# A change to a kernel

A Trainium2 kernel in Tile. Each change is traced through the code before it is run; then its result is given, and at the end why.

## The inputs

From the reference program:

~~~python
D_MODEL = 1024
BATCH = 1
SEQ = 512
DEPTH = 1
N_MEM = 256
NSA_WIDTH = D_MODEL // 2
HG_WIDTH = D_MODEL - NSA_WIDTH
NSA_HEAD_DIM = 64
NSA_HEADS = NSA_WIDTH // NSA_HEAD_DIM
NSA_KV_GROUPS = 2
NSA_HPG = NSA_HEADS // NSA_KV_GROUPS
CMP_BLOCK = 32
CMP_STRIDE = 16
CMP_HIDDEN = 256
SEL_BLOCK = 64
SEL_TOP_N = 16
WINDOW = 512
Q_BLOCK = 128
FORCE_BONUS = 1.0e4
HG_KEY_DIM = 128
HG_VAL_DIM = 128
HG_HEADS = HG_WIDTH // HG_VAL_DIM
HG_CHUNK = 64
XA_HEADS = 4
XA_HEAD_DIM = D_MODEL // XA_HEADS
MOE_GROUPS = 4
MOE_EXPERTS_PER_GROUP = 8
MOE_N_EXPERTS = MOE_GROUPS * MOE_EXPERTS_PER_GROUP
MOE_TOP_K = 2
MOE_D_FF = 512
MOE_BLOCK = 128
DEEPNORM_ALPHA = (2.0 * DEPTH) ** 0.25
DEEPNORM_BETA = (8.0 * DEPTH) ** -0.25
LN_EPS = 1e-5
RMS_EPS = 1e-6
NEG_INF = -1e30
NSA_Q_COLS = NSA_HEADS * NSA_HEAD_DIM
NSA_KV_COLS = NSA_KV_GROUPS * NSA_HEAD_DIM
NSA_GATE_COLS = NSA_HEADS * 3
HG_QF_COLS = HG_HEADS * HG_KEY_DIM
HG_IV_COLS = HG_HEADS * HG_VAL_DIM
~~~

The reference program's inputs, by name, type and shape:

~~~text
x: float32 [1, 512, 1024]
mem: float32 [1, 256, 1024]
w_in: float32 [1, 1024, 3352]
cmp_pe_k: float32 [1, 32, 64]
cmp_pe_v: float32 [1, 32, 64]
cmp_w1_k: float32 [1, 2048, 256]
cmp_w2_k: float32 [1, 256, 64]
cmp_w1_v: float32 [1, 2048, 256]
cmp_w2_v: float32 [1, 256, 64]
nsa_norm_g: float32 [1, 512]
hg_lb_logits: float32 [2, 512]
hg_norm_g: float32 [1, 128]
w_out: float32 [1, 1024, 1024]
ln1_g: float32 [1, 1024]
ln1_b: float32 [1, 1024]
xa_wq: float32 [1, 1024, 1024]
xa_wk: float32 [1, 1024, 1024]
xa_wv: float32 [1, 1024, 1024]
xa_wo: float32 [1, 1024, 1024]
ln2_g: float32 [1, 1024]
ln2_b: float32 [1, 1024]
moe_w_group: float32 [1, 1024, 4]
moe_b_group: float32 [1, 4]
moe_w_expert: float32 [1, 1024, 32]
moe_b_expert: float32 [1, 32]
moe_w_gate: float32 [1, 32, 1024, 512]
moe_w_up: float32 [1, 32, 1024, 512]
moe_w_down: float32 [1, 32, 512, 1024]
ln3_g: float32 [1, 1024]
ln3_b: float32 [1, 1024]
~~~

## The kernel

This version passes the check below. Parts that the changes do not touch are left out, as marked.

~~~python
from contextlib import ExitStack
from itertools import zip_longest
import numpy as np
import concourse.bacc as bacc
import concourse.bass as bass
import concourse.tile as tile
from concourse import mybir
from concourse.bass_utils import run_bass_kernel_spmd
F32 = mybir.dt.float32
F32R = mybir.dt.float32r
BF16 = mybir.dt.bfloat16
I32 = mybir.dt.int32
U8 = mybir.dt.uint8
AF = mybir.ActivationFunctionType
OP = mybir.AluOpType
AX = mybir.AxisListType
P = 128
S = 512
D = 1024
NT = S // P
KD = D // P
NEG = -1e30
ALPHA = 2.0 ** 0.25
LN_EPS = 1e-5
RMS_EPS = 1e-6
NE = 32
SLOTS = 2 * S
FF = 512
RING_A, RING_B, RING_C = 7, 12, 1
EARLY, FILLS = 5, (1, 1, 1, 2)
NOWHERE = 65536.0
FITS = "an expert has at most 512 tokens"
def body(ctx, tc, A, out):
    nc = tc.nc
    V, SC, PO, PE, SP = nc.vector, nc.scalar, nc.gpsimd, nc.tensor, nc.sync
    const = ctx.enter_context(tc.tile_pool(name="const", bufs=1))
    lnp = ctx.enter_context(tc.tile_pool(name="lnp", bufs=4))
    cP = ctx.enter_context(ExitStack())
    psum = cP.enter_context(tc.tile_pool(name="psum", bufs=1, space=bass.MemoryType.PSUM))
    cA = ctx.enter_context(ExitStack())
    cna = cA.enter_context(tc.tile_pool(name="cna", bufs=1))
    soft = cA.enter_context(tc.tile_pool(name="soft", bufs=2))
    strm = cA.enter_context(tc.tile_pool(name="strm", bufs=3))
    one = cA.enter_context(tc.tile_pool(name="one", bufs=1))
    res = cA.enter_context(tc.tile_pool(name="res", bufs=1))
    cR = ctx.enter_context(ExitStack())
    two = cR.enter_context(tc.tile_pool(name="two", bufs=1, side="right"))
    def slot(tag, name, shape, dt=F32):
        pool = res if tag[0] == "x" else one if tag[0] == "r" else two
        return pool.tile([P] + list(shape), dt, name=name, tag=tag)
    BANKS = {"ps": 4, "pj": 2, "ph": 2}
    turn = [0]
    def bank(name, tag=None):
        if tag is None:
            tag = ("ps", "pj", "ps", "ph", "ps", "pj", "ps", "ph")[turn[0] % 8]
            turn[0] += 1
        return psum.tile([P, 512], F32, name=name, tag=tag, bufs=BANKS[tag])
    def f(ap):
        return ap.bitcast(F32)
    def mm(o, l, r, start, stop):
        PE.matmul(o, l, r, start=start, stop=stop, skip_group_check=True)
    def mm3(o, lh, ll, rh, rl, start, stop):
        mm(o, lh, rh, start, False)
        mm(o, lh, rl, False, False)
        mm(o, ll, rh, False, stop)
    def parts(hi, lo, src, scale=None):
        if scale is None:
            SC.copy(hi, src)
            V.tensor_tensor(lo, src, f(hi), OP.subtract)
        else:
            SC.activation(hi, src, AF.Copy, scale=scale)
            V.scalar_tensor_tensor(lo, src, scale, f(hi), op0=OP.mult, op1=OP.subtract)
    SC.preload_act_table_set("natural_log_exp_and_others")
    xn = [slot(f"r{a}", f"xn{a}", [2, D]) for a in range(2)]
    for i in range(NT):
        (SP if i % 2 == 0 else SC).dma_start(xn[i // 2][:, i % 2, :], A["x"][0, i * P:(i + 1) * P, :])
    jmp = soft.tile([P, P], F32, name="jmp", tag="Pt")
    PO.iota(jmp, pattern=[[1, P]], base=0, channel_multiplier=-1, allow_small_or_imprecise_dtypes=True)
    ident = const.tile([P, P], F32, name="ident")
    V.tensor_scalar(ident, jmp, 0.0, None, op0=OP.is_equal)
    identb = cna.tile([P, P], BF16, name="identb")
    V.tensor_scalar(identb, jmp, 0.0, None, op0=OP.is_equal)
    maskb = cna.tile([P, P], BF16, name="maskb")
    V.tensor_scalar(maskb, jmp, 0.0, NEG, op0=OP.is_gt, op1=OP.mult)
    before = const.tile([P, P], BF16, name="before")
    V.tensor_scalar(before, jmp, 0.0, None, op0=OP.is_gt)
    ones = cna.tile([P, P], F32, name="ones")
    PO.memset(ones, 1.0)
    epsr = const.tile([P, 2], F32, name="epsr")
    PO.memset(epsr[:, 0:1], RMS_EPS)
    PO.memset(epsr[:, 1:2], LN_EPS)
    sm = soft.tile([48, P], F32, name="sm", tag="Pt")
    PO.memset(sm, 0.0)
    SP.dma_start(sm[0:8, :], A["hg_lb_logits"].rearrange("r (h k) -> (r h) k", k=P))
    SP.dma_start(sm[8:12, :], A["nsa_norm_g"].rearrange("o (c p) -> (o c) p", p=P))
    SP.dma_start(sm[12:13, :], A["hg_norm_g"])
    SP.dma_start(sm[16:32, :], A["cmp_pe_k"][0].rearrange("(j r) d -> j (r d)", r=2))
    SP.dma_start(sm[32:48, :], A["cmp_pe_v"][0].rearrange("(j r) d -> j (r d)", r=2))
    win = A["w_in"][0]
    def stream(todo, look=2, place={}, halves=None, in_order=0, on_dve=0):
        halves = halves or [(n, a) for n in range(len(todo)) for a in range(2)]
        raws = {}
        for n in range(len(halves) + look):
            if n < len(halves):
                t, a = halves[n]
                w = sum(s.shape[1] for s in todo[t])
                raw = cna.tile([P, 4, w], F32, name="raw", tag="raw", bufs=3)
# ... lines 108 to 112 left out
            if n >= look:
# ... lines 114 to 116 left out
                else:
                    hl = strm.tile([P, 2, 4, raw.shape[2]], F32R, name="hl", tag="hl", bufs=3)
# ... lines 119 to 123 left out
    def proj_parts(ws, rhs, outs):
        for a in range(2):
            w = next(ws)
            for c, o in enumerate(outs):
                cs = slice(c * P, (c + 1) * P)
                for k in range(4):
                    n = 4 * a + k
                    mm3(o, w[:, 0, k, cs], w[:, 1, k, cs], rhs(0, n), rhs(1, n), n == 0, n == KD - 1)
                yield
    def proj_T(ws, rhs, outs):
        for _ in proj_parts(ws, rhs, outs):
            pass
    def proj_N(ws, lhs, outs, ends=None):
        for a in range(2):
            w = next(ws)
            for i, o in enumerate(outs):
                for k in range(4):
                    n = 4 * a + k
                    mm3(o, lhs(0, n, i), lhs(1, n, i), w[:, 0, k, :], w[:, 1, k, :], n == 0 and i % 2 == 0, n == KD - 1)
                if a == 1 and ends:
                    ends(i)
    def halves_of_banks(name, n, tag=None):
        bs = [bank(name, tag) for _ in range(n // 2)]
        return bs, [bs[i // 2][:, (i % 2) * 256:(i % 2) * 256 + 256] for i in range(n)]
    def cols(c, n):
        return win[:, c:c + n]
    c0 = 1304
    CF, CQ, CI, CG = c0 + 512, c0, c0 + 1024, c0 + 1536
# ... lines 152 to 157 left out
    for i in range(NT):
        for a in range(2):
            ps = bank("pst")
            for k in range(4):
                PE.transpose(ps[:, k * P:(k + 1) * P], xn[i // 2][:, i % 2, (4 * a + k) * P:(4 * a + k + 1) * P], ident)
            ts = slice(i * P, (i + 1) * P)
            parts(xT[0][a][:, :, ts], xT[1][a][:, :, ts], ps.rearrange("p (k t) -> p k t", t=P))
    def x_rhs(r, n):
        return xT[r][n // 4][:, n % 4, :]
    def x_lhs(r, n, i):
        return xT[r][n // 4][:, n % 4, i * P:(i + 1) * P]
    CT = slot("r3", "CT", [2, 2, S])
    pk = [bank("psc") for _ in range(2)]
# ... lines 171 to 176 left out
    KK = [slot(f"k{s}", f"KK{s}", [2, 2, S], F32R) for s in range(2)]
# ... lines 178 to 187 left out
    smT = cna.tile([P, 48], F32, name="smT")
# ... lines 189 to 191 left out
    lbt = cna.tile([P, 4, 4], F32, name="lbt")
# ... lines 193 to 199 left out
    lb = cna.tile([P, 2, 4], F32, name="lb")
    V.tensor_tensor(lb[:, 0, :], lbt[:, 1, :], lbt[:, 3, :], OP.mult)
    V.tensor_scalar(lb[:, 1, :], lb[:, 0, :], -1.0, 1.0, op0=OP.mult, op1=OP.add)
    lm = cna.tile([P, 8, P], U8, name="lm")
    xor = soft.tile([P, 2, P], I32, name="xor", tag="PT", bufs=3)
# ... lines 205 to 207 left out
    xf = soft.tile([P, 2, P], F32, name="xf", tag="PT", bufs=3)
# ... lines 209 to 215 left out
    QS = [slot(f"q{a}", f"QS{a}", [4, S], F32R) for a in range(2)]
# ... lines 217 to 229 left out
    VN = slot("r5", "VN", [2, NT * 256])
    CMs = VN[:, 1].rearrange("p (a c) -> p a c", a=2)
    VN = VN[:, 0].rearrange("p (i c) -> p i c", c=256)
# ... lines 233 to 238 left out
    gT = soft.tile([24, S], F32, name="gT", tag="Pt")
# ... lines 240 to 243 left out
    G = cna.tile([P, NT, 24], F32, name="G")
# ... lines 245 to 271 left out
    hid = soft.tile([P, 2, 256], F32, name="hid", tag="PT", bufs=3)
# ... lines 273 to 283 left out
    for c in range(2):
        PE.transpose(ps[:, c * P:(c + 1) * P], hid[:, c * P:(c + 1) * P], ident)
    hT = spare[:, 256:512].rearrange("p (c t) -> p c t", t=P)
    V.tensor_copy(hT, ps[:, 0:256].rearrange("p (c t) -> p c t", t=P))
    hv = spare[:, 512:1024].rearrange("p (g c r n) -> p g c r n", g=2, c=2, n=32)
    for g in range(2):
        V.tensor_copy(hv[:, g], hT[:, :, 64 + 32 * g:96 + 32 * g].unsqueeze(2).to_broadcast([P, 2, 4, 32]))
    ps = bank("pskc", "ph")
    for c in range(2):
        mm(ps[:, 0:64], w2[0][:, c, :], hT[:, c, 0:64], c == 0, c == 1)
    KC = slot("r2", "KC", [2, 8, P], F32R)
    PO.memset(f(KC), 0.0)
# ... lines 296 to 299 left out
    VC = cna.tile([P, 2, 2, P], F32, name="VC")
# ... lines 301 to 313 left out
    CC = slot("r3", "CC", [2, 2, S])
# ... lines 315 to 321 left out
    for i in range(NT):
# ... lines 323 to 326 left out
        st = soft.tile([P, 3, 8], F32, name="sct")
# ... lines 328 to 344 left out
    ON = slot("x1", "ON", [4, S])
    def nsa_pair(hp, fill=None):
        g = hp // 2
        oT = bank("oT", "ps")
        PTs = {}
        for b in range(2):
            for r in range(2):
                h = 2 * hp + r
                Pt = soft.tile([P, 1280], F32, name="Pt")
                st = soft.tile([P, 3, 4], F32, name="st")
# ... lines 355 to 373 left out
                PT = soft.tile([P, 1280], F32, name="PT", bufs=3)
# ... lines 375 to 387 left out
            for j in range(NT):
                for r in range(2):
                    n = (NT - j) * P
                    mm(oT[r * 64:(r + 1) * 64, j * P:S], VN[:, j, b * P + g * 64:b * P + g * 64 + 64],
                       PTs[r][:, offt[j]:offt[j] + n], b == 0 and j == 0, False)
        mm(oT, VC[:, g, hp % 2, :], PcT[:, g, :], False, True)
        SC.copy(ON[:, hp, :], oT)
    Q0 = slot("x0", "Q0", [4, S])
    F_ = slot("r0", "F", [4, S])
    K_ = slot("r1", "K", [4, S])
    def hgrn_f():
        for c in range(2):
            pf = [bank("psf", "pj") for _ in range(2)]
            proj_T(ws, x_rhs, pf)
            hs = slice(2 * c, 2 * c + 2)
            for n in range(2):
                V.tensor_scalar(K_[:, 2 * c + n, :], pf[n], -43.0, None, op0=OP.max)
            SC.activation(K_[:, hs], K_[:, hs], AF.Exp, scale=-1.0)
            SC.activation(K_[:, hs], K_[:, hs], AF.Ln, bias=1.0)
            SC.activation(K_[:, hs], K_[:, hs], AF.Exp, scale=-1.0)
            for n in range(2):
                h = 2 * c + n
# ... lines 410 to 412 left out
    def hgrn_q():
        for c in range(2):
            pf = [bank("psq", "pj") for _ in range(2)]
            proj_T(ws, x_rhs, pf)
            for n in range(2):
                SC.copy(Q0[:, 2 * c + n], pf[n])
    HI = slot("r4", "HI", [NT, 512])
    def hgrn_i():
        for c in range(2):
            bs, os_ = halves_of_banks("psi", NT, "pj")
            proj_N(ws, x_lhs, os_)
            for n in range(2):
                SC.copy(HI[:, 2 * n:2 * n + 2, c * 256:(c + 1) * 256], bs[n].rearrange("p (i c) -> p i c", c=256))
    KL = K_
    OH = Q0
    def hgrn_head(h):
        ATT = cna.tile([P, 1280], F32, name="ATT", bufs=2)
        AD = ATT[:, 0:S].rearrange("p (a t) -> p a t", t=P)
        PO.memset(AD, 0.0)
        def level_out(n, lhs, rhs):
            ps = bank("psl", "ph")
            for a in range(4):
                ts = slice(a * P, (a + 1) * P)
                mm(ps[:, ts], lhs[:, ts], rhs[:, ts], a == 0, a == 3)
            V.copy_predicated(AD, lm[:, n, :].unsqueeze(1).to_broadcast([P, 4, P]),
                              ps.rearrange("p (a t) -> p a t", t=P))
        qu, kl, cm = QU[:, h], KL[:, h], F_[:, h]
        CM = CMs[:, h % 2]
# ... lines 441 to 454 left out
        QK = soft.tile([P, 3, P], F32, name="QK", tag="Pt")
# ... lines 456 to 476 left out
    QU = slot("r2", "QU", [4, S])
    def nsa(hp):
        for _ in nsa_pair(hp):
            pass
    def hgrn(*heads):
        for _ in zip_longest(*[hgrn_head(h) for h in heads]):
            pass
# ... lines 484 to 491 left out
    HG = slot("q0", "HG", [4, S])
    SG = slot("t3", "SG", [4, S])
    def gates():
        for c in range(2):
            pf = [bank("psgt", "pj") for _ in range(2)]
            yield from proj_parts(ws, x_rhs, pf)
            for n in range(2):
                V.tensor_copy(HG[:, 2 * c + n, :], pf[n])
# ... lines 500 to 503 left out
    def rms(rr, pr, n):
        SC.activation(rr, pr, AF.Ln, scale=1.0 / n, bias=epsr[:, 0:1])
        SC.activation(rr, rr, AF.Exp, scale=-0.5)
    SQ = slot("r1", "SQ", [4, S])
    RR = slot("r4", "RR", [4, S])
# ... lines 509 to 514 left out
    HH, HL, NH = (slot(f"t{r}", f"mix{r}", [4, S], F32R) for r in range(3))
    NL = slot("q1", "NL", [4, S], F32R)
    def wcols(nm):
        return [[A[nm][0][:, c * 256:(c + 1) * 256]] for c in range(4)]
    def gated():
        for h in range(0, 4, 2):
            hs = slice(h, h + 2)
            V.tensor_scalar(SG[:, hs], HG[:, hs], -43.0, None, op0=OP.max)
            SC.activation(SG[:, hs], SG[:, hs], AF.Exp, scale=-1.0)
            SC.activation(SG[:, hs], SG[:, hs], AF.Ln, bias=1.0)
            SC.activation(SG[:, hs], SG[:, hs], AF.Exp, scale=-1.0)
            V.tensor_tensor(SG[:, hs], SG[:, hs], HG[:, hs], OP.mult)
            V.tensor_tensor(OH[:, hs], OH[:, hs], SG[:, hs], OP.mult)
            SC.copy(HH[:, hs], OH[:, hs])
            V.tensor_tensor(HL[:, hs], OH[:, hs], f(HH[:, hs]), OP.subtract)
    wo_ = stream(wcols("w_out"), halves=[(0, 1), (1, 1), (0, 0), (1, 0), (2, 1), (2, 0), (3, 1), (3, 0)])
    om = {}
    def out_half(c, hi, lo, first, ends=None):
        w = next(wo_)
        if first:
            om[c] = halves_of_banks("psm", NT, ("pj", "ph", None, None)[c])[1]
        for i, o in enumerate(om[c]):
            ts = slice(i * P, (i + 1) * P)
            for k in range(4):
                mm3(o, hi[:, k, ts], lo[:, k, ts], w[:, 0, k, :], w[:, 1, k, :], first and k == 0 and i % 2 == 0,
                    not first and k == 3)
            if ends:
                ends(i)
            yield
    def fills():
        n = 0
        for _ in fill:
            n += 1
            yield
        gated()
        for _ in ws:
            pass
        for c in range(2):
            yield from out_half(c, HH, HL, True)
    fl = fills()
    def steps():
        for n in FILLS:
            for _ in range(n):
                next(fl)
            yield
# ... lines 560 to 564 left out
    for c in range(4):
        sq = soft.tile([P, S], F32, name="sq", tag="PT", bufs=3)
# ... lines 567 to 571 left out
    rr = soft.tile([P, S], F32, name="rr", tag="PT", bufs=3)
# ... lines 573 to 577 left out
    def bcast_rows(t, names):
        for n, nm in enumerate(names):
            SP.dma_start(t[:, n, :], A[nm].to_broadcast([P, D]))
        return t
    stats = {}
    def statistics(xs, i, c, key, n):
        if (key, i) not in stats:
            stats[key, i] = lnp.tile([P, 4, 6], F32, name="bst")[:, 0:n, :]
        V.bn_stats(stats[key, i][:, c, :], xs)
    def residual(xs, ps, i, c, key):
        V.scalar_tensor_tensor(xs, xs, ALPHA, ps, op0=OP.mult, op1=OP.add)
        statistics(xs, i, c, key, 4)
    def moments(i, key):
        ag = lnp.tile([P, 4], F32, name="bag")
        mean, rs = ag[:, 0:1], ag[:, 2:3]
        V.bn_aggr(ag[:, 0:2], stats[key, i].rearrange("p a b -> p (a b)"))
        V.tensor_scalar(mean, mean, -1.0, None, op0=OP.mult)
        SC.activation(rs, ag[:, 1:2], AF.Ln, bias=epsr[:, 1:2])
        SC.activation(rs, rs, AF.Exp, scale=-0.5)
        return mean, rs
    def normalise(xt, mean, rs, gb):
        V.scalar_tensor_tensor(xt, xt, mean, gb[:, 0, :], op0=OP.add, op1=OP.mult)
        V.scalar_tensor_tensor(xt, xt, rs, gb[:, 1, :], op0=OP.mult, op1=OP.add)
# ... lines 601 to 604 left out
    def tok(x, i):
        return x[i // 2][:, i % 2, :]
    for c, half in ((0, 0), (1, 0), (2, 1), (2, 0), (3, 1), (3, 0)):
        cs = slice(c * 256, (c + 1) * 256)
# ... lines 609 to 616 left out
    for m in range(2):
        SP.dma_start(mn[:, m, :], A["mem"][0, m * P:(m + 1) * P, :])
    mT = [slot(f"r{4 + r}", f"mT{r}", [KD, 256], F32R) for r in range(2)]
    for m in range(2):
        for a in range(2):
            ps = bank("psmt")
            for k in range(4):
                PE.transpose(ps[:, k * P:(k + 1) * P], mn[:, m, (4 * a + k) * P:(4 * a + k + 1) * P], ident)
            ks, ts = slice(4 * a, 4 * a + 4), slice(m * P, (m + 1) * P)
            parts(mT[0][:, ks, ts], mT[1][:, ks, ts], ps.rearrange("p (k t) -> p k t", t=P))
    XV = [slot(f"r{r}", f"XV{r}", [2, D], F32R) for r in range(2)]
    ws = stream(wcols("xa_wv") + wcols("xa_wk") + wcols("xa_wq"))
# ... lines 629 to 634 left out
    for i in range(NT):
        for a in range(2):
            ps = bank("pst")
            for k in range(4):
                PE.transpose(ps[:, k * P:(k + 1) * P], tok(x1, i)[:, (4 * a + k) * P:(4 * a + k + 1) * P], ident)
            ts = slice(i * P, (i + 1) * P)
            parts(x1T[0][a][:, :, ts], x1T[1][a][:, :, ts], ps.rearrange("p (k t) -> p k t", t=P))
    XK = [slot(f"k{r}", f"XK{r}", [KD, 256], F32R) for r in range(2)]
    for c in range(4):
# ... lines 644 to 647 left out
    XO = []
    for h in range(4):
        XQ = slot(f"q{h % 2}", "XQ", [2, 2, S], F32R)
# ... lines 651 to 654 left out
        Px = soft.tile([P, 1280], F32, name="Px", tag="Pt")[:, 0:1024].rearrange("p (i m) -> p i m", m=256)
        st = soft.tile([P, 3, 4], F32, name="st")
        for i in range(NT):
            ps = bank("psxs", "ps")
            for kk in range(2):
                n = 2 * h + kk
                ts = slice(i * P, (i + 1) * P)
                mm3(ps[:, 0:256], XQ[:, 0, kk, ts], XQ[:, 1, kk, ts], XK[0][:, n, :], XK[1][:, n, :], kk == 0, kk == 1)
            V.tensor_reduce(st[:, 0, i:i + 1], ps[:, 0:256], AX.X, OP.max, negate=True)
            SC.activation(Px[:, i, :], ps[:, 0:256], AF.Exp, bias=st[:, 0, i:i + 1], accum_out=st[:, 1, i:i + 1])
        V.reciprocal(st[:, 2, :], st[:, 1, :])
        V.tensor_tensor(Px, Px, st[:, 2, :].unsqueeze(2).to_broadcast([P, NT, 256]), OP.mult)
        PXT = [soft.tile([P, 1280], F32R, name=f"PXT{r}", tag="PT", bufs=3)[:, 0:1024].rearrange("p (m t) -> p m t", t=S)
# ... lines 668 to 686 left out
    W = {}
    ringA = ctx.enter_context(tc.tile_pool(name="ringA", bufs=1, side="right", reuse_waits="tile"))
    ring = [(ringA, n) for n in range(RING_A)]
    cT = ctx.enter_context(ExitStack())
    rt = cT.enter_context(tc.tile_pool(name="rt", bufs=1, side="right", reuse_waits="tile"))
    cL = ctx.enter_context(ExitStack())
    late = cL.enter_context(tc.tile_pool(name="late", bufs=1, side="right", reuse_waits="tile"))
    sent = [0]
    def next_place(shape, name):
        pool, place = ring.pop(0)
        ring.append((pool, place))
        sent[0] += 1
        return pool.tile([P] + shape, F32, name=name, tag=f"w{place}")
    def pump(n=6):
        for e, kind, hf in wsrc[sent[0]:sent[0] + n]:
            t = next_place([2, D] if kind == "d" else [4, FF], f"w{kind}")
            if kind == "d":
                src = A["moe_w_down"][0, e, hf * 256:(hf + 1) * 256, :]
            else:
                src = A["moe_w_gate" if kind == "g" else "moe_w_up"][0, e, hf * 512:(hf + 1) * 512, :]
            SP.dma_start(t, src.rearrange("(p k) c -> p k c", p=P))
            W[e, kind, hf] = t
    def more(ctx, name, places):
        pool = ctx.enter_context(tc.tile_pool(name=name, bufs=1, reuse_waits="tile"))
        ring[:0] = [(pool, len(ring) + n) for n in range(places)]
        pump(places)
    scratch = late.tile([P, 1012], F32, name="scratch")
# ... lines 714 to 719 left out
    gbt = late.tile([P, 4, P], F32, name="gbt", tag="x2T", bufs=2)[0:16, 0, :]
# ... lines 721 to 734 left out
    onesb = rt.tile([P, P], BF16, name="onesb")
# ... lines 736 to 740 left out
    def o_lhs(r, n, i):
        return XO[n // 2][:, r, n % 2, i * P:(i + 1) * P]
    for c in range(2):
        bs, os_ = halves_of_banks("psm", NT)
# ... lines 745 to 747 left out
    for _ in ws:
        pass
    pump(RING_A)
    x2d = ctx.enter_context(tc.tile_pool(name="x2d", bufs=1, space=bass.MemoryType.DRAM)).tile([S, D], F32, name="x2d")
    pslg = bank("pslg", "ph")
    def logits(i, a):
        xt = late.tile([P, 4, P], F32, name="x2T", bufs=2)
        ps = bank("psxt", "pj")
        for k in range(4):
            PE.transpose(ps[:, k * P:(k + 1) * P], tok(x2, i)[:, (4 * a + k) * P:(4 * a + k + 1) * P], ident)
        SC.copy(xt, ps.rearrange("p (k t) -> p k t", t=P))
        for k in range(4):
            mm(pslg[:, i * 36:i * 36 + 36], xt[:, k, :], wr[:, 4 * a + k, :], a == 0 and i == 0 and k == 0, a == 1 and k == 3)
    for i in range(NT):
        logits(i, 0)
    for i in range(NT):
        ps = bank("psm", "ps")
        for c in range(2):
            for k in range(KD):
                w = w4[2 * c + k // 4]
                mm3(ps[:, c * 256:(c + 1) * 256], o_lhs(0, k, i), o_lhs(1, k, i), w[:, 0, k % 4, :], w[:, 1, k % 4, :],
                    c == 0 and k == 0, c == 1 and k == KD - 1)
        for c in range(2):
            residual(tok(x2, i)[:, (2 + c) * 256:(3 + c) * 256], ps[:, c * 256:(c + 1) * 256], i, 2 + c, 2)
# ... lines 772 to 783 left out
class Router:
    def __init__(self, nc, pool, scratch):
        self.nc = nc
        used = [0]
        def t(n, shape, dt=F32):
            return pool.tile([P] + shape, dt, name=n, bufs=1)
        def s(n):
            used[0] += n
            return scratch[:, used[0] - n:used[0]]
        self.io = s(32)
        nc.gpsimd.iota(self.io, pattern=[[1, 32]], base=0, channel_multiplier=0, allow_small_or_imprecise_dtypes=True)
        self.ion = {}
        for n in (4, 32):
            self.ion[n] = s(n)
            nc.vector.tensor_scalar(self.ion[n], self.io[:, 0:n], -float(n), None, op0=OP.add)
        self.ohg = s(4 * NT).rearrange("p (i n) -> p i n", n=4)
        self.em, self.tmp = (s(32 * NT).rearrange("p (i n) -> p i n", n=32) for _ in range(2))
        self.idx = s(NT)
        self.lg = t("lg", [NT, 36])
        self.oh = t("oh", [2, NT, 32])
        self.asg = t("asg", [NT, 32], BF16)
        self.gm, self.m1, self.m2 = (t(n, [NT]) for n in ("gm", "m1", "m2"))
    def __call__(self, i0, i1):
        V, s, k = self.nc.vector, slice(i0, i1), i1 - i0
        def bc(ap, n):
            return ap[:, s].unsqueeze(2).to_broadcast([P, k, n])
        def row(ap, n):
            return ap.unsqueeze(1).to_broadcast([P, k, n])
        def first(vals, mx, n, oh):
            t = self.tmp[:, s, 0:n]
            V.tensor_tensor(t, vals, bc(mx, n), OP.is_equal)
            V.scalar_tensor_tensor(t, t, -float(n), row(self.io[:, 0:n], n), op0=OP.mult, op1=OP.add)
            V.tensor_reduce(self.idx[:, s], t, AX.X, OP.min)
            V.tensor_tensor(oh[:, s], row(self.ion[n], n), bc(self.idx, n), OP.is_equal)
        gl, el, em = self.lg[:, s, 0:4], self.lg[:, s, 4:36], self.em[:, s]
        V.tensor_reduce(self.gm[:, s], gl, AX.X, OP.max)
# ... lines 820 to 823 left out
        V.tensor_reduce(self.m1[:, s], em, AX.X, OP.max)
        oh1, oh2 = self.oh[:, 0], self.oh[:, 1]
        first(em, self.m1, 32, oh1)
        V.scalar_tensor_tensor(em, oh1[:, s], 3.0 * NEG, em, op0=OP.mult, op1=OP.add)
# ... lines 828 to 830 left out
def moe(ctx, tc, A, out, x2, x2d, env):
    nc = tc.nc
    V, SC, PO, PE, SP = nc.vector, nc.scalar, nc.gpsimd, nc.tensor, nc.sync
    bank, ident, before, onesb, f = (env[k] for k in ("bank", "ident", "before", "onesb", "f"))
    tok, mm, pump, W, route, epsr = (env[k] for k in ("tok", "mm", "pump", "W", "route", "epsr"))
    env["more"](ctx, "ringB", RING_B)
    mc = ctx.enter_context(tc.tile_pool(name="mc", bufs=1, reuse_waits="tile"))
    regs = mc.tile([1, NE], I32, name="regs")
    weight = mc.tile([P, 2, NT], F32, name="weight")
    first_x, first_y = (mc.tile([P, NE // 2], I32, name=f"first_{n}") for n in "xy")
    later_x, later_y = (mc.tile([P, 4, NE], I32, name=f"later_{n}") for n in "xy")
    ms = ctx.enter_context(tc.tile_pool(name="ms", bufs=1, reuse_waits="tile"))
    cG = ExitStack()
    gp = cG.enter_context(tc.tile_pool(name="gp", bufs=1, reuse_waits="tile"))
    def iota(name, shape, pattern, multiplier, dt=F32, base=0):
        t = gp.tile([P] + shape, dt, name=name)
        PO.iota(t, pattern=pattern, base=base, channel_multiplier=multiplier, allow_small_or_imprecise_dtypes=True)
        return t
    J = 2 * NT
    sl = iota("sl", [64], [[1, 64]], 0)
    sl2 = iota("sl2", [512], [[1, 512]], 0, base=64)
    own = iota("own", [1], [[0, 1]], 1)
    own2 = iota("own2", [4], [[P, 4]], 1, base=64)
    tid = gp.tile([P, J, 2], BF16, name="tid")
    PO.iota(tid[:, :, 0], pattern=[[0, J]], base=0, channel_multiplier=1, allow_small_or_imprecise_dtypes=True)
    PO.iota(tid[:, :, 1], pattern=[[P, J]], base=0, channel_multiplier=0, allow_small_or_imprecise_dtypes=True)
    V.tensor_scalar(own[64:P], own[64:P], -64.0, None, op0=OP.add)
    oh, asg = route.oh, route.asg
    ohp = oh.rearrange("p n i e -> p (n i) e")
    psr = bank("psr", "ph")
    for i in range(NT):
        o = psr[:, i * 32:(i + 1) * 32]
        for j in range(i):
            mm(o, onesb, asg[:, j, :], False, False)
        mm(o, before, asg[:, i, :], i == 0, False)
    for j in range(NT):
        mm(psr[:, 128:160], onesb, asg[:, j, :], False, j == NT - 1)
    pairs = gp.tile([P, J, 2, NE], BF16, name="pairs")
    V.tensor_tensor(pairs, ohp.unsqueeze(2).to_broadcast([P, J, 2, NE]), tid.unsqueeze(3).to_broadcast([P, J, 2, NE]), OP.mult)
    pos = gp.tile([P, 2, NT, 32], F32, name="pos")
    d = gp.tile([P, J], F32, name="d")
    V.tensor_tensor(pos, oh, psr[:, 0:128].rearrange("p (i e) -> p i e", e=32).unsqueeze(1).to_broadcast([P, 2, NT, 32]), OP.mult)
    V.tensor_reduce(d, pos.rearrange("p n i e -> p (n i) e"), AX.X, OP.add)
    at = gp.tile([P, J, 64], BF16, name="at")
    V.tensor_tensor(at, sl.unsqueeze(1).to_broadcast([P, J, 64]), d.unsqueeze(2).to_broadcast([P, J, 64]), OP.is_equal)
    ps = bank("psid", "ph")
    for j in range(J):
        for q in range(2):
            mm(ps[q * 64:q * 64 + 64, 0:32], at[:, j], pairs[:, j, :, q:NE:2], j == 0, j == J - 1)
    cnt = gp.tile([P, NE], F32, name="cnt")
    V.tensor_copy(cnt, psr[:, 128:160])
    def numbers_of(lo, hi, none, x, y, shape, name):
        t = gp.tile([P] + shape, F32, name=f"{name}t")
        h = gp.tile([P] + shape, F32, name=f"{name}h")
        V.tensor_scalar(h, hi, float(S), -float(S), op0=OP.is_ge, op1=OP.mult)
        V.tensor_tensor(t, none, lo, OP.add)
        V.tensor_tensor(t, t, hi, OP.add)
        V.tensor_tensor(x, t, h, OP.add)
        V.tensor_copy(y, t)
    none = gp.tile([P, NE // 2], F32, name="none")
    for q in range(2):
        r = slice(q * 64, q * 64 + 64)
        V.tensor_scalar(none[r], cnt[r, q:NE:2], own[r], NOWHERE, op0=OP.is_le, op1=OP.mult)
    numbers_of(ps[:, 0:16], ps[:, 16:32], none, first_x, first_y, [NE // 2], "f")
    steps = iota("steps", [5], [[P, 5]], 0, base=-64)
    V.memset(steps[:, 0:1], 128.0)
    nb = gp.tile([1, NE, 5], F32, name="nb")
    V.tensor_tensor(nb, cnt[0:1].unsqueeze(2).to_broadcast([1, NE, 5]), steps[0:1].unsqueeze(1).to_broadcast([1, NE, 5]), OP.is_gt)
    nbs = gp.tile([1, NE], F32, name="nbs")
    V.tensor_reduce(nbs, nb, AX.X, OP.add)
    V.tensor_copy(regs, nbs)
    def mark_later_slots():
        marks = []
        for n, tag in ((4, "ox"), (2, "oh"), (2, "oT")):
            t = ms.tile([P, n, 512], BF16, name="marks", tag=tag)
            for k in range(n):
                V.tensor_scalar(t[:, k], sl2, d[:, len(marks):len(marks) + 1], None, op0=OP.is_equal)
                marks.append(t[:, k])
        return marks
    def later_slots(marks):
        ps = bank("psl", "o")
        for j in range(J):
            for c in range(4):
                mm(ps[:, c * 64:c * 64 + 64], marks[j][:, c * P:(c + 1) * P], pairs[:, j].rearrange("p v e -> p (v e)"),
                   j == 0 and c == 0, j == J - 1)
        ps = ps[:, 0:256].rearrange("p (c v e) -> p c v e", v=2, e=NE)
        none = gp.tile([P, 4, NE], F32, name="none2")
        for c in range(4):
            V.tensor_scalar(none[:, c], cnt, own2[:, c:c + 1], NOWHERE, op0=OP.is_le, op1=OP.mult)
        numbers_of(ps[:, :, 0], ps[:, :, 1], none, later_x, later_y, [4, NE], "l")
    def bc(ap, n):
        return ap.unsqueeze(2).to_broadcast([P, NT, n])
    def weights_of_tokens():
        gs, gw, ex = (gp.tile([P, NT], F32, name=f"r{n}") for n in range(3))
        w1, w2 = weight[:, 0], weight[:, 1]
        gl = route.lg[:, :, 0:4]
        V.tensor_tensor(gl, gl, bc(route.gm, 4), OP.subtract)
        SC.activation(gl, gl, AF.Exp)
        V.tensor_reduce(gs, gl, AX.X, OP.add)
        V.reciprocal(gw, gs)
        V.tensor_tensor(ex, route.m2, route.m1, OP.subtract)
        SC.activation(ex, ex, AF.Exp)
        V.tensor_scalar(w1, ex, 1.0, None, op0=OP.add)
        V.reciprocal(w1, w1)
        V.tensor_tensor(w1, w1, gw, OP.mult)
        V.tensor_tensor(w2, w1, ex, OP.mult)
    weights_of_tokens()
    env["cP"].close()
    banks = ctx.enter_context(tc.tile_pool(name="banks", bufs=1, space=bass.MemoryType.PSUM, reuse_waits="tile"))
    def bank(name, tag):
        return banks.tile([P, 512], F32, name=name, tag=tag)
    yd = ctx.enter_context(tc.tile_pool(name="yd", bufs=1, space=bass.MemoryType.DRAM)).tile([2 * S, D], F32, name="yd")
    scattered = []
    def scatter(Y, idx):
        t = PO.indirect_dma_start(out=yd, out_offset=bass.IndirectOffsetOnAxis(ap=idx, axis=0), in_=Y, in_offset=None,
                                  bounds_check=2 * S - 1, oob_is_err=False)
        for o in scattered:
            tc.declare_no_dep(t.ins, o, reason="rows of other slots")
        scattered.append(t.ins)
    def fetch(rows, idx):
        PO.indirect_dma_start(out=rows, out_offset=None, in_=x2d, in_offset=bass.IndirectOffsetOnAxis(ap=idx, axis=0),
                              bounds_check=S - 1, oob_is_err=False)
    def turned(xT, rows, copies, tags):
        for a in range(2):
            ps = bank("psgt", tags[a])
            for k in range(4):
                PE.transpose(ps[:, k * P:(k + 1) * P], rows[:, a * 512 + k:(a + 1) * 512:4], ident)
            copies[a](xT[:, 4 * a:4 * a + 4, :], ps.rearrange("p (k t) -> p k t", t=P))
    def gate_up(ps, x, e, steps):
        for k in steps:
            for q in range(2):
                mm(ps[q * 64:q * 64 + 64, :], x[:, k, :], W[e, "ug"[q], k // 4][:, k % 4, :], k == 0, k == KD - 1)
    def hidden(ps, hs):
        SC.activation(hs, ps[64:128, :], AF.Silu)
        V.tensor_tensor(hs, hs, ps[0:64, :], OP.mult)
    def turn(hs, hT):
        pt = bank("psht", "h")
        for c in range(4):
            PE.transpose(pt[:, c * 64:(c + 1) * 64], hs[:, c // 2 * 256 + c % 2:(c // 2 + 1) * 256:2], ident[0:64, 0:64])
        V.tensor_copy(hT, pt[:, 0:256])
    def down(ps, hT, e, Y):
        for c in range(4):
            for q in range(2):
                mm(ps[q * 64:q * 64 + 64, :], hT[:, c * 64:(c + 1) * 64],
                   W[e, "d", c // 2][:, c % 2, q * 512:q * 512 + 512], c == 0, c == 3)
        for q in range(2):
            SC.copy(Y[:, q * 512:q * 512 + 512], ps[q * 64:q * 64 + 64, :])
    class Expert:
        def __init__(self, e):
            self.e, self.c, self.r = e, e // 2, slice(e % 2 * 64, e % 2 * 64 + 64)
            self.x = xT[self.c][:, :, self.r]
            if e % 2 == 0:
                Ys[self.c] = ms.tile([P, D], F32, name="Y", bufs=2)
        def gate_up(self, steps):
            if steps[0] == 0:
                self.ps = bank("psgu", f"g{self.e % 2}")
            gate_up(self.ps, self.x, self.e, steps)
            if steps[-1] == KD - 1:
                hidden(self.ps, hs)
        def turn(self):
            turn(hs, hT)
        def down(self):
            down(bank("psy", f"y{self.e % 2}"), hT, self.e, Ys[self.c][self.r])
        def send(self):
            if self.e % 2:
                scatter(Ys[self.c], first_y[:, self.c:self.c + 1])
    def block64(e, rows, tiles, idx):
        xe, hs, hT = tiles[0][:, :, 0:64], tiles[1][0:64], tiles[2][:, 0:256]
        tags = "o", f"y{e % 2}"
        for a in range(2):
            ps = bank("psgt", tags[a])
            for k in range(4):
                PE.transpose(ps[:, k * 64:(k + 1) * 64], rows[0:64, a * 512 + k:(a + 1) * 512:4], ident[0:64, 0:64])
            (SC.copy if a else V.tensor_copy)(xe[:, 4 * a:4 * a + 4, :], ps[:, 0:256].rearrange("p (k t) -> p k t", t=64))
        ps = bank("psg", "o")
        gate_up(ps, xe, e, range(KD))
        hidden(ps, hs)
        turn(hs, hT)
        down(bank("psy", tags[1]), hT, e, rows[0:64])
        scatter(rows, idx)
    def block128(e, rows, tiles, idx):
        xe, hs, hT = tiles
        tags = "o", f"y{e % 2}"
        turned(xe, rows, (V.tensor_copy, SC.copy), tags)
        ps = {}
        for kind, tag in zip("gu", tags):
            ps[kind] = bank(f"ps{kind}", tag)
            for k in range(KD):
                mm(ps[kind], xe[:, k, :], W[e, kind, k // 4][:, k % 4, :], k == 0, k == KD - 1)
            if kind == "g":
                SC.activation(hs, ps["g"], AF.Silu)
        V.tensor_tensor(hs, hs, ps["u"], OP.mult)
        pt = bank("psht", "h")
        for c in range(4):
            PE.transpose(pt[:, c * P:(c + 1) * P], hs[:, c // 2 * 256 + c % 2:(c // 2 + 1) * 256:2], ident)
        V.tensor_copy(hT, pt)
        for h in range(2):
            ps = bank("psy", tags[h])
            hh = slice(h * 512, h * 512 + 512)
            for c in range(4):
                mm(ps, hT[:, c * P:(c + 1) * P], W[e, "d", c // 2][:, c % 2, hh], c == 0, c == 3)
            (V.tensor_copy if h else SC.copy)(rows[:, hh], ps)
        scatter(rows, idx)
    def later_blocks(e, n, rows):
        def tiles():
            return [ms.tile([P] + c, F32, name=t) for t, c in (("ox", [KD, P]), ("oh", [512]), ("oT", [512]))]
        with tc.If(n > 0, label=f"later{e}"):
            with tc.If(n > 1) as more:
                ts = tiles()
                block128(e, rows, ts, later_y[:, 0, e:e + 1])
                with tc.If(n > 2):
                    with tc.For_i(2, n) as c:
                        c = nc.s_assert_within(c - 1, 1, 3, skip_runtime_bounds_check_because=FITS)
                        idx = ms.tile([P, 2], I32, name="oi")
                        for m, t in enumerate((later_x, later_y)):
                            V.tensor_copy(idx[:, m:m + 1], t[:, bass.ds(c, 1), e:e + 1].rearrange("p c e -> p (c e)"))
                        fetch(rows, idx[:, 0:1])
                        block128(e, rows, ts, idx[:, 1:2])
            with more.Else():
                block64(e, rows, tiles(), later_y[:, 0, e:e + 1])
    def number(e):
        return nc.values_load(regs[0:1, e:e + 1], min_val=0, max_val=5, skip_runtime_bounds_check_because=FITS)
    xr, xT, Ys = {}, {}, {}
    def fetch_pair(c):
        xr[c] = ms.tile([P, D], F32, name="xr", bufs=2)
        if c < 2:
            PO.memset(xr[c], 0.0)
        fetch(xr[c], first_x[:, c:c + 1])
    def turn_pair(c):
        xT[c] = ms.tile([P, KD, P], F32, name="xT", bufs=2)
        turned(xT[c], xr[c], (V.tensor_copy, SC.copy), ("t0", "t1"))
    def step(now, last):
        now.gate_up((0, 1))
        last and last.turn()
        now.gate_up((2, 3))
        last and last.down()
        now.gate_up((4, 5, 6, 7))
    with tc.manual_schedule(engines={mybir.EngineType.PE, mybir.EngineType.DVE, mybir.EngineType.Activation, mybir.EngineType.Pool}):
        hs = ms.tile([64, 512], F32, name="hs")
        hT = ms.tile([P, 256], F32, name="hT")
        rows = ms.tile([P, D], F32, name="xo")
        fetch_pair(0)
        fetch_pair(1)
        for t in (hs, rows):
            PO.memset(t, 0.0)
        turn_pair(0)
        marks = mark_later_slots()
        last = None
        for e in range(NE):
            now = Expert(e)
            n = number(e)
            if e > 0:
                fetch(rows, later_x[:, 0, e:e + 1])
            if e % 2 and e < NE - 1:
                turn_pair(e // 2 + 1)
                if e < NE - 3:
                    fetch_pair(e // 2 + 2)
            tc.mark_branch_hint_location(f"later{e}", "LikelyTaken", engines=[mybir.EngineType.PE])
            step(now, last)
            if last:
                last.send()
                pump(2)
            else:
                later_slots(marks)
                fetch(rows, later_x[:, 0, 0:1])
                cG.close()
                env["cT"].close()
                env["more"](ctx, "ringC", RING_C)
            later_blocks(e, n, rows)
            pump(4)
            last = now
    place = env["next_place"]
    x3 = [place([2, D], "x3") for _ in range(2)]
    gb3 = place([2, D], "gb3")
    g3, b3 = gb3[:, 0, :], gb3[:, 1, :]
    line = place([2, D], "line")[0:1]
    one = place([P], "one")[0:1]
    root = ms.tile([P, 1], F32, name="root")
    for n, nm in enumerate(("ln3_g", "ln3_b")):
        SP.dma_start(line[:, n, :], A[nm])
    for i in range(NT - 1):
        SP.dma_start(tok(x3, i), x2d[i * P:(i + 1) * P, :])
    V.memset(one, 1.0)
    def last_down():
        last.turn()
        last.down()
        last.send()
        behind = tc.keep_in_program_order
        behind(PO.dma_start(tok(x3, NT - 1), x2d[(NT - 1) * P:NT * P, :]))
        behind(SC.activation(root, epsr[:, 1:2], AF.Sqrt))
        for n in range(2):
            for h in range(2):
                ps = bank("psgb3", f"g{h}")
                hh = slice(h * 512, h * 512 + 512)
                behind(PE.matmul(ps, one, line[:, n, hh], start=True, stop=True))
                behind(V.tensor_copy(gb3[:, n, hh], ps))
        for i in range(NT):
            behind(SC.activation(tok(x3, i), tok(x3, i), AF.Copy, scale=ALPHA))
    last_down()
    yg = [place([2, D], "yg") for _ in range(NT)]
    for i in range(NT):
        for n in range(2):
            (SP, SC)[n].dma_start(yg[i][:, n, :], yd[n * S + i * P:n * S + (i + 1) * P, :])
    for i in range(NT):
        xt = tok(x3, i)
        st = ms.tile([P, 4], F32, name="st", bufs=4)
        mean, rs, shift = st[:, 0:1], st[:, 1:2], st[:, 2:3]
        V.scalar_tensor_tensor(xt, yg[i][:, 0, :], weight[:, 0, i:i + 1], xt, op0=OP.mult, op1=OP.add)
        V.scalar_tensor_tensor(xt, yg[i][:, 1, :], weight[:, 1, i:i + 1], xt, op0=OP.mult, op1=OP.add, accum_out=mean)
        V.tensor_scalar(mean, mean, -1.0 / D, None, op0=OP.mult)
        SC.activation(yg[i][:, 0, :], xt, AF.Square, bias=mean, accum_out=rs)
        SC.activation(rs, rs, AF.Sqrt, scale=1.0 / D, bias=epsr[:, 1:2])
        if i < 2:
            V.reciprocal(rs, rs)
            V.tensor_tensor(shift, mean, rs, OP.mult)
            SC.activation(xt, xt, AF.Identity, scale=rs, bias=shift)
            PO.tensor_tensor(xt, xt, g3, OP.mult)
# ... lines 1148 to 1160 left out
ARGS = ["x", "mem", "w_in", "cmp_pe_k", "cmp_pe_v", "cmp_w1_k", "cmp_w2_k", "cmp_w1_v", "cmp_w2_v", "nsa_norm_g",
# ... lines 1162 to 1164 left out
def build(nc, shapes):
    aps = {n: nc.dram_tensor(f"in_{n}_dram", shapes[n], F32, kind="ExternalInput").ap() for n in ARGS}
    o = nc.dram_tensor("out_0_dram", (1, S, D), F32, kind="ExternalOutput").ap()
    with tile.TileContext(nc) as tc, ExitStack() as ctx:
        pass
        body(ctx, tc, aps, o)
def kernel(**inputs):
    arrays = {n: np.ascontiguousarray(inputs[n]) for n in ARGS}
    nc = bacc.Bacc("TRN2", target_bir_lowering=False, num_devices=1)
    build(nc, {n: a.shape for n, a in arrays.items()})
    r = run_bass_kernel_spmd(nc, [{f"in_{n}_dram": a for n, a in arrays.items()}], core_ids=[0])
    return r.results[0]["out_0_dram"]
~~~

## The check

Each version is built for the chip and then run in the instruction-level simulator with its race detector on. The run must end, and the outputs must be finite and agree with the reference within bounds. A version can fail by a data race, a semaphore race, a deadlock, NaN or inf, wrong values, a read of memory that it has not written, or a refusal by the build. The simulator fills memory that was never written with NaN and refuses most reads of bytes that still belong to an earlier tile. Tile gives a tile its slot at its first write; tiles of one tag take their slots in the order in which the code first writes them, while other ready work may be reordered; a deadlock over slots is found when the kernel is built.

## Change 1, to the kernel above

~~~diff
--- before.py
+++ after.py
@@ -26,7 +26,7 @@
 NE = 32
 SLOTS = 2 * S
 FF = 512
-RING_A, RING_B, RING_C = 7, 12, 1
+RING_A, RING_B, RING_C = 7, 12, 3
 EARLY, FILLS = 5, (1, 1, 1, 2)
 NOWHERE = 65536.0
 FITS = "an expert has at most 512 tokens"
@@ -901,7 +901,7 @@
     V.tensor_copy(regs, nbs)
     def mark_later_slots():
         marks = []
-        for n, tag in ((4, "ox"), (2, "oh"), (2, "oT")):
+        for n, tag in ((4, "ox"), (4, "Y")):
             t = ms.tile([P, n, 512], BF16, name="marks", tag=tag)
             for k in range(n):
                 V.tensor_scalar(t[:, k], sl2, d[:, len(marks):len(marks) + 1], None, op0=OP.is_equal)
@@ -980,7 +980,7 @@
             self.e, self.c, self.r = e, e // 2, slice(e % 2 * 64, e % 2 * 64 + 64)
             self.x = xT[self.c][:, :, self.r]
             if e % 2 == 0:
-                Ys[self.c] = ms.tile([P, D], F32, name="Y", bufs=2)
+                Ys[self.c] = ms.tile([P, D], F32, name="Y")
         def gate_up(self, steps):
             if steps[0] == 0:
                 self.ps = bank("psgu", f"g{self.e % 2}")
@@ -995,7 +995,7 @@
             if self.e % 2:
                 scatter(Ys[self.c], first_y[:, self.c:self.c + 1])
     def block64(e, rows, tiles, idx):
-        xe, hs, hT = tiles[0][:, :, 0:64], tiles[1][0:64], tiles[2][:, 0:256]
+        xe, hs = tiles[0][:, :, 0:64], tiles[1][0:64]
         tags = "o", f"y{e % 2}"
         for a in range(2):
             ps = bank("psgt", tags[a])
@@ -1005,11 +1005,12 @@
         ps = bank("psg", "o")
         gate_up(ps, xe, e, range(KD))
         hidden(ps, hs)
+        hT = ms.tile([P, 256], F32, name="oT", tag="ox")
         turn(hs, hT)
         down(bank("psy", tags[1]), hT, e, rows[0:64])
         scatter(rows, idx)
     def block128(e, rows, tiles, idx):
-        xe, hs, hT = tiles
+        xe, hs = tiles
         tags = "o", f"y{e % 2}"
         turned(xe, rows, (V.tensor_copy, SC.copy), tags)
         ps = {}
@@ -1023,6 +1024,7 @@
         pt = bank("psht", "h")
         for c in range(4):
             PE.transpose(pt[:, c * P:(c + 1) * P], hs[:, c // 2 * 256 + c % 2:(c // 2 + 1) * 256:2], ident)
+        hT = ms.tile([P, 512], F32, name="oT", tag="ox")
         V.tensor_copy(hT, pt)
         for h in range(2):
             ps = bank("psy", tags[h])
@@ -1033,7 +1035,7 @@
         scatter(rows, idx)
     def later_blocks(e, n, rows):
         def tiles():
-            return [ms.tile([P] + c, F32, name=t) for t, c in (("ox", [KD, P]), ("oh", [512]), ("oT", [512]))]
+            return [ms.tile([P] + c, F32, name=t) for t, c in (("ox", [KD, P]), ("oh", [512]))]
         with tc.If(n > 0, label=f"later{e}"):
             with tc.If(n > 1) as more:
                 ts = tiles()
@@ -1052,8 +1054,8 @@
         return nc.values_load(regs[0:1, e:e + 1], min_val=0, max_val=5, skip_runtime_bounds_check_because=FITS)
     xr, xT, Ys = {}, {}, {}
     def fetch_pair(c):
-        xr[c] = ms.tile([P, D], F32, name="xr", bufs=2)
-        if c < 2:
+        xr[c] = ms.tile([P, D], F32, name="xr")
+        if c == 0:
             PO.memset(xr[c], 0.0)
         fetch(xr[c], first_x[:, c:c + 1])
     def turn_pair(c):
@@ -1070,10 +1072,10 @@
         hT = ms.tile([P, 256], F32, name="hT")
         rows = ms.tile([P, D], F32, name="xo")
         fetch_pair(0)
-        fetch_pair(1)
         for t in (hs, rows):
             PO.memset(t, 0.0)
         turn_pair(0)
+        fetch_pair(1)
         marks = mark_later_slots()
         last = None
         for e in range(NE):
~~~

### Trace

1. The diff, in order.
 - `RING_C` goes from 1 to 3, adding two weight places of 8192 bytes per partition.
 - `mark_later_slots` uses tags "ox" (4 marks) and "Y" (4 marks), where it used "ox", "oh" and "oT".
 - `Ys` goes from two buffers to one.
 - `block64` and `block128` no longer receive `hT`. Each makes it after the gate and up products, under `tag="ox"`.
 - `tiles()` returns two tiles, "ox" and "oh".
 - `xr` goes from two buffers to one, and only pair 0 is memset.
 - `fetch_pair(1)` moves behind `turn_pair(0)`.

2. Ring. Does a larger ring overwrite a live weight? `more` puts the new places at the front and pumps them at once, so the list then runs A, B, C from oldest to newest. The sends are 7, 12 and 3, which makes 22. `pump(4)` at e = 0 therefore reuses the places of sends 0 to 3 by tag, after `later_blocks(0)`. `pump(2)` at e = 1 takes the next two, after `last.down()`. Reuse still starts at the oldest send, and each new tile waits for its predecessor's release. Near the end the slice `wsrc[sent[0]:sent[0] + n]` simply gets short. The ring order holds.

3. Space, in bytes per partition after ring C opens, from printed lines with small tiles padded to 32.
 - Rings: 22 × 8192 = 180224.
 - `ms`: ox 4096, oh 2048, Y 4096, xr 4096, xT 8192, hs 2048, hT 1024, xo 4096, and oi, root and four st at 192. Total 29888.
 - `mc`: 128 + 32 + 128 + 1024 = 1312.
 - `const`: 512 + 256 + 32 = 800.
 - `lnp`: 384 + 128 = 512.

 The sum is 212736. The Trainium skill's SBUF page gives about 208 KiB usable, which is 212992. The printed tiles fit with little to spare. Tiles on omitted lines could alter that, so a refusal for space is possible but not shown.

4. Marks. Do 4 bf16 marks fit in "Y", and are they dead before Y is written? 4 × 512 × 2 is 4096 bytes, the size of `[P, D]` F32. The eight marks are indexed 0 to 7 through `d[:, len(marks):...]`, and d has J = 8 columns. They are read by `later_slots(marks)` at e = 0. `Expert(0)` calls `ms.tile` for Y before that, but the slot is taken at the first write, which is `down` of expert 0, run in `step` at e = 1. The "ox" marks are likewise read before `later_blocks(0)` writes its `ox`. Both lives end in time.

5. One Y buffer. Expert 0 is downed at e = 1 and expert 1 at e = 2, and `send` of expert 1 follows that step. Ys[1] is first written at e = 3, by the `down` of expert 2. In the middle, Ys[7] is scattered at e = 16 and Ys[8] is first written at e = 17. At the end, Ys[14] is scattered at e = 30. Ys[15] gets expert 30 at e = 31 and expert 31 in `last_down`. The next write follows the scatter in the code, so the release can be met.

6. One xr buffer. `turn_pair(0)` reads xr[0], then `fetch_pair(1)` gathers xr[1]. At e = 1 `turn_pair(1)` comes before `fetch_pair(2)`, and at e = 27 `turn_pair(14)` comes before `fetch_pair(15)`. At e = 29 only the turn runs. Each reader precedes the next writer. Does the missing memset for pair 1 expose NaN in rows that the bounds check skips? With one slot, pair 1 lands on the bytes that pair 0's memset filled, so the skipped rows stay finite. Rows beyond the count have scatter index at or above `NOWHERE`, so their results are dropped. Finite bytes are there.

7. `block64`. `xe` is `tiles[0]` under "ox". Its last read is `gate_up(ps, xe, e, range(KD))`, and `tiles()` is called afresh for this branch. The new `hT` is first written in `turn`, behind those reads. `hT` is `[P, 256]`, and `down` reads columns up to 255. The release of `xe` depends only on earlier instructions, so this path resolves.

8. `block128`, first call. `ts = tiles()` stands outside the call: `ts = tiles()` then `block128(e, rows, ts, later_y[:, 0, e:e + 1])`. Inside, `turned(xe, ...)` writes `xe`, which takes the only "ox" slot (`ms` has `bufs=1`). Sixteen matmuls read it, and then `hT = ms.tile([P, 512], F32, name="oT", tag="ox")` is first written by `V.tensor_copy(hT, pt)`. That write needs the slot which `xe` holds. When is `xe` released? A release depends on all accessors of the tile.

9. The accessors of that `xe` do not end with the first call. Under `tc.If(n > 2)` and `tc.For_i(2, n)` the code runs `block128(e, rows, ts, idx[:, 1:2])` with the same `ts`. Its `turned(xe, ...)` writes ts[0] again and its matmuls read it again. So ts[0] stays alive through the loop body, behind the first `tensor_copy(hT, pt)`.

10. Can the later accesses run first? They sit behind the first call in three ways. The second `turned` reads `rows`, fetched after the first call's scatter, which reads rows written from products of the first `hT`. The region is under `tc.manual_schedule` for PE, DVE, Activation and Pool. The loop is a nested conditional block, a unit behind it. So the first `hT` waits for a release of `xe` that needs the loop, and the loop needs the first `hT`. That is a cycle. It is in the traced code even if n never exceeds 2 at run time, because the branches are all built. Earlier, `oT` had its own tag and one tile shared by both calls, so no slot changed hands.

11. The loop's own body has the same trouble: its `hT` also asks for "ox" while ts[0], which the first call accesses too, stays held into the next trip. `hs`, under "oh", stays one tile per `ts` and asks for nothing new.

12. Weighing. The ring, Y, xr, marks and `block64` hold. The space total is tight but fits by the printed lines. The `block128` slot cycle exists on every schedule, is met at build for expert 0, and comes before any numbers are produced. The forecast is a deadlock over the "ox" slot, between `xe` of `ts` and the first `hT`.

Verdict before the run: it deadlocks (chance of passing: 5 in 100).

### Result

The version deadlocked.

~~~text
DeadlockException: Deadlock detected!
Tile oT_5450 (needed by I-5451, InstTensorCopy from kernel.py::1028) is waiting for a slot of tag 'ox' of pool 'ms' (bufs=1); all of that tag's slots are held by ox_5411.
If the tiles on a line above must be live at the same time, raise bufs= for their tag or give some of them another tag.
  line 1176, in kernel: build(nc, {n: a.shape for n, a in arrays.items()})
  line 1170, in build: with tile.TileContext(nc) as tc, ExitStack() as ctx:
~~~

## Trying a fix

Steps 8 to 11 found this fault: `oT_5450`, written at line 1028, waits for the one "ox" slot held by `ox_5411`, the `ts[0]` that the loop reuses. Each `block128` call needs its own `tiles()`, so that `xe` ends before that call's `hT`.

~~~diff
--- before.py
+++ after.py
@@ -1039,6 +1039,5 @@
         with tc.If(n > 0, label=f"later{e}"):
             with tc.If(n > 1) as more:
-                ts = tiles()
-                block128(e, rows, ts, later_y[:, 0, e:e + 1])
+                block128(e, rows, tiles(), later_y[:, 0, e:e + 1])
                 with tc.If(n > 2):
                     with tc.For_i(2, n) as c:
@@ -1048,5 +1047,5 @@
                             V.tensor_copy(idx[:, m:m + 1], t[:, bass.ds(c, 1), e:e + 1].rearrange("p c e -> p (c e)"))
                         fetch(rows, idx[:, 0:1])
-                        block128(e, rows, ts, idx[:, 1:2])
+                        block128(e, rows, tiles(), idx[:, 1:2])
             with more.Else():
                 block64(e, rows, tiles(), later_y[:, 0, e:e + 1])
~~~

The last reads of `xe` are now the gate and up matmuls of its own call, before `hT` is written, and `hT` ends with the down matmuls before the loop writes a new `xe`. "oh" also changes hands between calls, after the transposes of `hs`. No bytes are added. The remaining risks are slots changing hands inside the loop, where `idx` already does so, and the few spare bytes from `RING_C` at 3, which left-out tiles might use. Chance of passing: 84 in 100.

The patched version passed the check.

The run confirms that the "ox" deadlock is gone and that the build finds room with `RING_C` at 3; the patched version was not run on a chip. The patch cures the fault and keeps all of the change. It gives up the one `hs` that both calls shared, which the fault did not require: making `xe` alone inside `block128` would be another place to mend. Neither hunk was tested alone.

## Why change 1 failed

The rule is the message's, that all slots of the tag are held, together with the code: a release depends on all accessors of a tile, and `ts[0]` had accessors in two calls around a write that wanted its one slot. In the earlier kernel `oT` had its own tag, so `hT` asked for no slot of `xe` and sharing `ts` cost nothing.

On a chip. The build stops while the instructions are being ordered, so no program exists and nothing reaches a chip.

The trace in hindsight. The forecast was right, by the real cause. Steps 8 to 10 decided it, and they hold. Recounted: 22 × 8192 = 180224, `ms` 29888, sum 212736, just within about 208 KiB; the eight marks; and the Y and xr trips all agree.

Step 11, that ts[0] stays held into "the next trip", is an inference about loop release that no run tested apart from the first cycle. Step 3 left open tiles on omitted lines; the patched version, with the same ring and `ms` tags, settles that doubt, and with it the single xr and Y buffers of steps 5 and 6 under the simulator.

To carry over. When a tile is moved to a one-slot tag to reuse a dead tile's bytes, find the last accessor of that earlier tile over every call that receives it, loop bodies included, and check that it comes before the new tile's first write.
